# Evacuating the feature-major projection sums from PSUM, with the hi and lo activation halves combined on the way out

A Trainium2 kernel in Tile, reviewed for correctness before it was run.

## The reference

~~~python
import math
import jax, jax.numpy as jnp
from jax import lax
import numpy as np
D_MODEL = 1024
BATCH = 1
SEQ = 256
DEPTH = 2
MEM_LEN = 256
CHUNK = 64
Q_BLOCK = 128
ROPE_THETA = 10000.0
EPS = 1e-6
NEG_BIG = -1e30
DIFF_HEADS = 8
DIFF_HD = 64
DIFF_VD = 2 * DIFF_HD
DIFF_W = DIFF_HEADS * DIFF_VD
LRU_W = D_MODEL
LRU_BLOCKS = 8
LRU_BW = LRU_W // LRU_BLOCKS
CONV_W = 4
RG_C = 8.0
XATTN_HEADS = 4
XATTN_HD = D_MODEL // XATTN_HEADS
XATTN_W = XATTN_HEADS * XATTN_HD
N_BRANCH = 3
D_FF = 4 * D_MODEL
IN_SPLITS = (
    2 * DIFF_HEADS * DIFF_HD,
    2 * DIFF_HEADS * DIFF_HD,
    DIFF_W,
    LRU_W,
    LRU_W,
    XATTN_W,
    N_BRANCH * D_MODEL,
)
N_IN = sum(IN_SPLITS)
kernel_name = 'hybrid_diffattn_rglru_memxattn_gated'
def rms_norm(x, g):
    xf = x.astype(jnp.float32)
    y = xf * lax.rsqrt(jnp.mean(xf * xf, axis=-1, keepdims=True) + EPS)
    return (y * g.astype(jnp.float32)).astype(x.dtype)
def in_projection(h, w):
    outs = []
    start = 0
    for n in IN_SPLITS:
        outs.append(h @ w[:, start:start + n])
        start += n
    return outs
def rope_tables(seq_len):
    half = DIFF_HD // 2
    pos = jnp.arange(seq_len, dtype=jnp.float32)
    inv = 1.0 / (ROPE_THETA ** (jnp.arange(half, dtype=jnp.float32) / half))
    ang = pos[:, None] * inv[None, :]
    return jnp.cos(ang), jnp.sin(ang)
def apply_rope(t, cos, sin):
    half = DIFF_HD // 2
    c = cos[:, None, None, :]
    s = sin[:, None, None, :]
    tf = t.astype(jnp.float32)
    t1, t2 = tf[..., :half], tf[..., half:]
    return jnp.concatenate([t1 * c - t2 * s, t2 * c + t1 * s], axis=-1).astype(t.dtype)
def diff_attention(q, k, v, lam, subln_g, lam_init):
    B, S = q.shape[0], q.shape[1]
    nq = S // Q_BLOCK
    scale = DIFF_HD ** -0.5
    qt = q.transpose(3, 0, 2, 1, 4)
    kt = k.transpose(3, 0, 2, 1, 4)
    k1, k2 = kt[0], kt[1]
    vt = v.transpose(0, 2, 1, 3)
    qblocks = qt.reshape(2, B, DIFF_HEADS, nq, Q_BLOCK, DIFF_HD).transpose(3, 0, 1, 2, 4, 5)
    key_chunk = jnp.arange(S) // CHUNK
    def block(args):
        qb, idx = args
        q_chunk = (idx * Q_BLOCK + jnp.arange(Q_BLOCK)) // CHUNK
        mask = key_chunk[None, :] <= q_chunk[:, None]
        s1 = jnp.einsum('bhqd,bhkd->bhqk', qb[0], k1).astype(jnp.float32) * scale
        s2 = jnp.einsum('bhqd,bhkd->bhqk', qb[1], k2).astype(jnp.float32) * scale
        p1 = jax.nn.softmax(jnp.where(mask, s1, NEG_BIG), axis=-1)
        p2 = jax.nn.softmax(jnp.where(mask, s2, NEG_BIG), axis=-1)
        p = p1 - lam * p2
        return jnp.einsum('bhqk,bhkv->bhqv', p.astype(vt.dtype), vt)
    out = lax.map(block, (qblocks, jnp.arange(nq)))
    out = out.transpose(1, 0, 3, 2, 4).reshape(B, S, DIFF_HEADS, DIFF_VD)
    out = rms_norm(out, subln_g) * (1.0 - lam_init)
    return out.reshape(B, S, DIFF_W)
def causal_conv(x, w, b):
    S = x.shape[1]
    xp = jnp.pad(x, ((0, 0), (CONV_W - 1, 0), (0, 0)))
    y = xp[:, 0:S] * w[0]
    for t in range(1, CONV_W):
        y = y + xp[:, t:t + S] * w[t]
    return y + b
def rg_lru(x, wa, ba, wi, bi, lam):
    B, S, W = x.shape
    xf = x.astype(jnp.float32)
    xb = xf.reshape(B, S, LRU_BLOCKS, LRU_BW)
    r = jax.nn.sigmoid(jnp.einsum('bsnc,ncd->bsnd', xb, wa.astype(jnp.float32)).reshape(B, S, W)
                       + ba.astype(jnp.float32))
    i = jax.nn.sigmoid(jnp.einsum('bsnc,ncd->bsnd', xb, wi.astype(jnp.float32)).reshape(B, S, W)
                       + bi.astype(jnp.float32))
    log_a = -RG_C * r * jax.nn.softplus(-lam.astype(jnp.float32))
    a = jnp.exp(log_a)
    u = jnp.sqrt(-jnp.expm1(2.0 * log_a)) * (i * xf)
    def combine(left, right):
        a_l, u_l = left
        a_r, u_r = right
        return a_l * a_r, a_r * u_l + u_r
    _, hs = lax.associative_scan(combine, (a, u), axis=1)
    return hs.astype(x.dtype)
def memory_attention(zq, mem, g_mem, w_kv):
    B, S = zq.shape[0], zq.shape[1]
    M = mem.shape[1]
    q = zq.reshape(B, S, XATTN_HEADS, XATTN_HD)
    kv = (rms_norm(mem, g_mem) @ w_kv).reshape(B, M, 2, XATTN_HEADS, XATTN_HD)
    s = jnp.einsum('bshd,bmhd->bhsm', q, kv[:, :, 0]).astype(jnp.float32) * (XATTN_HD ** -0.5)
    p = jax.nn.softmax(s, axis=-1)
    o = jnp.einsum('bhsm,bmhd->bshd', p.astype(q.dtype), kv[:, :, 1])
    return o.reshape(B, S, XATTN_W)
def setup_inputs(seed: int = 0) -> dict:
    key = jax.random.key(seed)
    ks = iter(jax.random.split(key, 40))
    f32 = jnp.float32
    def nrm(shape, scale):
        return jax.random.normal(next(ks), shape, f32) * scale
    def gain(shape):
        return 1.0 + 0.05 * jax.random.normal(next(ks), shape, f32)
    x = jax.random.normal(next(ks), (BATCH, SEQ, D_MODEL), f32)
    mem = jax.random.normal(next(ks), (BATCH, MEM_LEN, D_MODEL), f32)
    u = jax.random.uniform(next(ks), (DEPTH, LRU_W), f32, minval=0.9, maxval=0.999)
    a0 = u ** (1.0 / RG_C)
    rg_lambda = jnp.log(a0) - jnp.log1p(-a0)
    return {
        'x': x,
        'mem': mem,
        'norm_mix_pre': gain((DEPTH, D_MODEL)),
        'norm_mix_post': gain((DEPTH, D_MODEL)),
        'norm_mlp_pre': gain((DEPTH, D_MODEL)),
        'norm_mlp_post': gain((DEPTH, D_MODEL)),
        'norm_mem': gain((DEPTH, D_MODEL)),
        'w_in': nrm((DEPTH, D_MODEL, N_IN), D_MODEL ** -0.5),
        'b_gate': nrm((DEPTH, N_BRANCH, D_MODEL), 0.1),
        'lambda_q1': nrm((DEPTH, DIFF_HD), 0.1),
        'lambda_k1': nrm((DEPTH, DIFF_HD), 0.1),
        'lambda_q2': nrm((DEPTH, DIFF_HD), 0.1),
        'lambda_k2': nrm((DEPTH, DIFF_HD), 0.1),
        'diff_subln': gain((DEPTH, DIFF_VD)),
        'conv_w': nrm((DEPTH, CONV_W, LRU_W), CONV_W ** -0.5),
        'conv_b': nrm((DEPTH, LRU_W), 0.02),
        'rg_wa': nrm((DEPTH, LRU_BLOCKS, LRU_BW, LRU_BW), LRU_BW ** -0.5),
        'rg_ba': nrm((DEPTH, LRU_W), 0.1),
        'rg_wi': nrm((DEPTH, LRU_BLOCKS, LRU_BW, LRU_BW), LRU_BW ** -0.5),
        'rg_bi': nrm((DEPTH, LRU_W), 0.1),
        'rg_lambda': rg_lambda,
        'w_kv_mem': nrm((DEPTH, D_MODEL, 2 * XATTN_W), D_MODEL ** -0.5),
        'w_proj_attn': nrm((DEPTH, DIFF_W, D_MODEL), DIFF_W ** -0.5),
        'w_proj_lru': nrm((DEPTH, LRU_W, D_MODEL), LRU_W ** -0.5),
        'w_proj_mem': nrm((DEPTH, XATTN_W, D_MODEL), XATTN_W ** -0.5),
        'w_out': nrm((DEPTH, D_MODEL, D_MODEL), D_MODEL ** -0.5),
        'w_mlp_up': nrm((DEPTH, D_MODEL, D_FF), D_MODEL ** -0.5),
        'w_mlp_down': nrm((DEPTH, D_FF, D_MODEL), D_FF ** -0.5),
    }
def reference(x, mem, norm_mix_pre, norm_mix_post, norm_mlp_pre, norm_mlp_post, norm_mem,
              w_in, b_gate, lambda_q1, lambda_k1, lambda_q2, lambda_k2, diff_subln,
              conv_w, conv_b, rg_wa, rg_ba, rg_wi, rg_bi, rg_lambda, w_kv_mem,
              w_proj_attn, w_proj_lru, w_proj_mem, w_out, w_mlp_up, w_mlp_down):
    B, S, _ = x.shape
    cos, sin = rope_tables(S)
    for l in range(DEPTH):
        h = rms_norm(x, norm_mix_pre[l])
        zq, zk, zv, zx, zy, zxq, zg = in_projection(h, w_in[l])
        q = apply_rope(zq.reshape(B, S, DIFF_HEADS, 2, DIFF_HD), cos, sin)
        k = apply_rope(zk.reshape(B, S, DIFF_HEADS, 2, DIFF_HD), cos, sin)
        v = zv.reshape(B, S, DIFF_HEADS, DIFF_VD)
        lam_init = 0.8 - 0.6 * math.exp(-0.3 * l)
        lam = (jnp.exp(jnp.sum(lambda_q1[l].astype(jnp.float32) * lambda_k1[l].astype(jnp.float32)))
               - jnp.exp(jnp.sum(lambda_q2[l].astype(jnp.float32) * lambda_k2[l].astype(jnp.float32)))
               + lam_init)
        y_attn = diff_attention(q, k, v, lam, diff_subln[l], lam_init)
        xc = causal_conv(zx, conv_w[l], conv_b[l])
        y_lru = rg_lru(xc, rg_wa[l], rg_ba[l], rg_wi[l], rg_bi[l], rg_lambda[l]) * jax.nn.gelu(zy)
        y_mem = memory_attention(zxq, mem, norm_mem[l], w_kv_mem[l])
        gates = jax.nn.sigmoid(zg.reshape(B, S, N_BRANCH, D_MODEL) + b_gate[l])
        merged = (gates[:, :, 0] * (y_attn @ w_proj_attn[l])
                  + gates[:, :, 1] * (y_lru @ w_proj_lru[l])
                  + gates[:, :, 2] * (y_mem @ w_proj_mem[l]))
        x = x + rms_norm(merged @ w_out[l], norm_mix_post[l])
        h = rms_norm(x, norm_mlp_pre[l])
        a = jax.nn.relu(h @ w_mlp_up[l])
        x = x + rms_norm((a * a) @ w_mlp_down[l], norm_mlp_post[l])
    return x
_drawn_inputs = setup_inputs
def setup_inputs(seed=0):
    import zlib
    import numpy as np
    out = dict(_drawn_inputs(seed))
    spreads = {}
    factors = {'norm_mem': 6.607,
     'lambda_k1': 13.75,
     'rg_ba': 28.264,
     'rg_bi': 13.903,
     'diff_subln': 5.463,
     'conv_b': 4.204,
     'lambda_q2': 8.0,
     'lambda_k2': 8.0,
     'rg_wa': 2.879}
    for name, (base, spread) in spreads.items():
        noise = np.random.default_rng([zlib.crc32(name.encode()), seed]).standard_normal(out[name].shape)
        drawn = base * np.exp(spread * noise) if base else spread * noise
        out[name] = __import__('jax').numpy.asarray(drawn.astype(out[name].dtype))
    for name, factor in factors.items():
        out[name] = (out[name] * factor).astype(out[name].dtype)
    return out
~~~

## The kernel before

This version passed the check below.

~~~python
import math
from contextlib import ExitStack, nullcontext
import concourse.bass as bass
import concourse.tile as tile
from concourse import mybir
from concourse._compat import with_exitstack
from concourse.masks import make_identity
F32 = mybir.dt.float32
F32R = mybir.dt.float32r
I32 = mybir.dt.int32
AF = mybir.ActivationFunctionType
ALU = mybir.AluOpType
AX = mybir.AxisListType
DEPTH = 2
D = 1024
S = 256
HEADS = 8
XH = 4
EPS = 1e-6
NEG_BIG = -1e30
RG_C = 8.0
P_MIX, P_MLP, P_MEM, P_CONV, P_CB, P_BA, P_BI, P_LAM, P_BG = 0, 1, 2, 3, 7, 8, 9, 10, 11
NVEC = 14
AHEAD = 5
def layer_plan(l):
    out = []
    if l == 0:
        out += kv_plan(0)
    out += [("xq", j) for j in range(4)]
    out += [("x", j) for j in range(4)]
    out += [("rg", 0)]
    out += [("y", j) for j in range(4)]
    for nm in "qkv":
        out += [(nm, j) for j in range(4)]
    for b, pj in ((2, "pm"), (1, "pl"), (0, "pa")):
        for j in range(4):
            out += [("g%d" % b, j), (pj, j)]
    out += [("wo", j) for j in range(4)]
    return out
def kv_plan(l):
    return [("mk", j) for j in range(4)] + [("mv", j) for j in range(4)]
def full_plan():
    out = []
    for l in range(DEPTH):
        out += [(l,) + c for c in layer_plan(l)]
        if l + 1 < DEPTH:
            out += [(l + 1,) + c for c in kv_plan(l + 1)[:4]]
        out += [(l, "up", j) for j in range(16)]
        out += [(l, "dn", j) for j in range(16)]
        if l + 1 < DEPTH:
            out += [(l + 1,) + c for c in kv_plan(l + 1)[4:]]
    return out
@with_exitstack
def trunk(ctx, tc, x_in, xt_in, mem_in, memt_in, w_in, par_in, lamv_in, post_in, rope_in, out):
    nc = tc.nc
    act, dve, pe, pool = nc.scalar, nc.vector, nc.tensor, nc.gpsimd
    const = ctx.enter_context(tc.tile_pool(name="const", bufs=1))
    p_raw = ctx.enter_context(tc.tile_pool(name="raw", bufs=3))
    p_hl = ctx.enter_context(tc.tile_pool(name="hl", bufs=5))
    p_pair = ctx.enter_context(tc.tile_pool(name="pair", bufs=6))
    p_tmp = ctx.enter_context(tc.tile_pool(name="tmp", bufs=9))
    p_sm = ctx.enter_context(tc.tile_pool(name="sm", bufs=4))
    ps_acc = ctx.enter_context(tc.tile_pool(name="psacc", bufs=2, space=bass.MemoryType.PSUM))
    ps_sc = ctx.enter_context(tc.tile_pool(name="pssc", bufs=1, space=bass.MemoryType.PSUM))
    ps_at = ctx.enter_context(tc.tile_pool(name="psat", bufs=2, space=bass.MemoryType.PSUM))
    def pair(name):
        return p_pair.tile([128, 4096], F32R, tag="pair", name=name)
    def hi(t):
        return t[:, 0:2048]
    def lo(t):
        return t[:, 2048:4096]
    def hl(t):
        return t.rearrange("p (s k n) -> p s k n", s=2, k=8)
    def duo(name):
        t = p_pair.tile([128, 4096], F32, tag="pair", name=name)
        return t[:, 0:2048], t[:, 2048:4096]
    def a8(name):
        return duo(name)[0]
    def f8(t):
        return t.rearrange("p (k n) -> p k n", k=8)
    def tmp(name, dt=F32):
        return p_tmp.tile([128, 512], dt, tag="tmp", name=name)
    def sm(name, n):
        return p_sm.tile([128, n], F32, tag="sm_" + name, name=name)
    def sc():
        return ps_sc.tile([128, 1024], F32, tag="sc", name="sc")
    def acc():
        return ps_acc.tile([128, 2, 512], F32, tag="acc", name="acc")
    def acc_tok():
        a = acc()
        return [a[:, t, :] for t in range(2)]
    def at():
        return ps_at.tile([128, 512], F32, tag="at", name="at")
    ident = const.tile([128, 128], F32, name="ident")
    make_identity(nc, ident)
    ones = const.tile([128, 128], F32, name="ones")
    dve.memset(ones, 1.0)
    par_all = const.tile([128, DEPTH * NVEC * 8 + DEPTH], F32, name="par")
    nc.sync.dma_start(out=par_all, in_=par_in)
    par = par_all[:, 0:DEPTH * NVEC * 8].rearrange("p (l v k) -> p l v k", l=DEPTH, v=NVEC)
    subln = par_all[:, DEPTH * NVEC * 8:DEPTH * NVEC * 8 + DEPTH]
    rope = const.tile([128, 2, 256], F32, name="rope")
    lamv = tmp("lamv").rearrange("p (l c d) -> p l c d", l=DEPTH, c=4)
    xt = const.tile([128, 2, 1024], F32, name="xt")
    mem_t = {}
    def load_memt(l):
        t = mem_t[l] = a8("mem")
        n = 4 if l == 0 else 1
        for i in range(n):
            sl = slice(i * 2048 // n, (i + 1) * 2048 // n)
            nc.sync.dma_start(out=t[:, sl], in_=memt_in[:, sl])
            yield
    def load_rows(dst, src):
        for i in range(2):
            nc.sync.dma_start(out=dst[:, i, :], in_=src[i * 128:(i + 1) * 128, :])
    plan = full_plan()
    state = {"dma": 0, "split": 0, "use": 0, "side": [], "ahead": AHEAD, "hold": None}
    raw_t, hl_t = {}, {}
    def issue_dma(i):
        if plan[i][1] == "rg":
            t = a8("rgw")
        else:
            t = p_raw.tile([128, 2048], F32, tag="raw", name="raw")
        if i > 0:
            nc.sync.dma_start(out=t, in_=w_in[i])
        raw_t[i] = t
        return t
    def issue_split(u):
        i, half = divmod(u, 2)
        if plan[i][1] == "rg":
            hl_t[u] = raw_t[i]
            return
        r = raw_t[i][:, half * 1024:(half + 1) * 1024]
        h = p_hl.tile([128, 1024], F32R, tag="wh", name="wh")
        l = p_hl.tile([128, 1024], F32R, tag="wl", name="wl")
        for sl in ((slice(0, 512), slice(512, 1024)) if u == 0 else (slice(0, 1024),)):
            act.copy(h[:, sl], r[:, sl])
            with tc.issue_after(state["hold"]) if state["hold"] is not None else nullcontext():
                dve.tensor_tensor(l[:, sl], r[:, sl], h[:, sl].bitcast(F32), op=ALU.subtract)
        hl_t[u] = (h, l)
    def weights(l, name, j, half):
        u = state["use"]
        i = u // 2
        assert plan[i] == (l, name, j) and u % 2 == half, (plan[i], (l, name, j, half))
        while state["dma"] < min(i + 4, len(plan)):
            issue_dma(state["dma"])
            state["dma"] += 1
        while state["split"] < min(u + state["ahead"], 2 * len(plan)):
            issue_split(state["split"])
            state["split"] += 1
        state["use"] += 1
        return hl_t.pop(u)
    def after():
        return tc.issue_after(state["mm"].ins)
    def side(gen, every=1):
        job = {"gen": gen, "every": every, "n": 0}
        state["side"].append(job)
        return job
    def step(job):
        with after():
            try:
                next(job["gen"])
            except StopIteration:
                state["side"].remove(job)
    def tick():
        for job in list(state["side"]):
            job["n"] += 1
            if job["n"] > 0 and job["n"] % job["every"] == 0:
                step(job)
    def flush(job):
        while job in state["side"]:
            step(job)
    def split_to(hi, lo, src, scale=None):
        if scale is None:
            act.copy(hi, src)
            dve.tensor_tensor(lo, src, hi.bitcast(F32), op=ALU.subtract)
        else:
            act.activation(out=hi, in_=src, func=AF.Copy, scale=scale)
            dve.scalar_tensor_tensor(lo, src, scale, hi.bitcast(F32), op0=ALU.mult, op1=ALU.subtract)
    def mm_feat(key, a):
        ps = acc()
        av = hl(a)
        for j in range(2):
            wh, wl = (f8(t) for t in weights(*key, j))
            o = ps[:, j, :]
            for k in range(8):
                pe.matmul(o.rearrange("p (s n) -> p s n", s=2), wh[:, k, :], av[:, :, k, :], start=(k == 0), stop=False)
                state["mm"] = pe.matmul(o[:, 0:256], wl[:, k, :], av[:, 0, k, :], start=False, stop=(k == 7))
            if j == 0:
                tick()
        z = tmp("z")
        dve.tensor_copy(two(z), ps[:, :, 0:256])
        dve.tensor_tensor(two(z), two(z), ps[:, :, 256:512], op=ALU.add)
        return z
    def mm_tok(pss, key, a_of, first, last, apart=False):
        def part(half, t, w):
            wh, wl = (a.rearrange("p (k n) -> p k n", k=2) for a in w)
            sl = slice(t * 128, (t + 1) * 128)
            for k in range(2):
                ah, al = a_of(2 * half + k)
                pe.matmul(pss[t], ah[:, sl], wh[:, k, :], start=(first and half == 0 and k == 0), stop=False)
                pe.matmul(pss[t], ah[:, sl], wl[:, k, :], start=False, stop=False)
                m = pe.matmul(pss[t], al[:, sl], wh[:, k, :], start=False, stop=(last and half == 1 and k == 1))
                state["mm"] = m
        if apart:
            ws = [weights(*key, half) for half in range(2)]
            for t in range(2):
                for half in range(2):
                    part(half, t, ws[half])
            return
        for half in range(2):
            w = weights(*key, half)
            for t in range(2):
                part(half, t, w)
            if half == 0:
                tick()
    def parts(a, k):
        return hl(a)[:, 0, k, :], hl(a)[:, 1, k, :]
    def rsqrt(ss, n, mul):
        v = sm("nv", n)
        dve.tensor_scalar(v, ss, mul, EPS, op0=ALU.mult, op1=ALU.add)
        y = sm("ny", n)
        a = sm("na", n)
        dve.tensor_scalar(y.bitcast(I32), v.bitcast(I32), 1, None, op0=ALU.logical_shift_right)
        dve.tensor_scalar(y.bitcast(I32), y.bitcast(I32), -1, 0x5F3759DF, op0=ALU.mult, op1=ALU.add)
        for _ in range(3):
            dve.tensor_tensor(a, y, y, op=ALU.mult)
            dve.scalar_tensor_tensor(a, a, -0.5, v, op0=ALU.mult, op1=ALU.mult)
            dve.scalar_tensor_tensor(y, a, 1.5, y, op0=ALU.add, op1=ALU.mult)
        return y
    def rsqrt2(v):
        n = v.shape[1]
        y, a = sm("ry", n), sm("ra", n)
        act.activation(out=y, in_=v, func=AF.Sqrt)
        dve.reciprocal(y, y)
        dve.tensor_tensor(a, y, y, op=ALU.mult)
        dve.scalar_tensor_tensor(a, a, -0.5, v, op0=ALU.mult, op1=ALU.mult)
        dve.scalar_tensor_tensor(y, a, 1.5, y, op0=ALU.add, op1=ALU.mult)
        return y
    def transposed(src, gain, a):
        for j in range(4):
            ps = at()
            for i in range(2):
                for t in range(2):
                    f = 2 * j + i
                    pe.transpose(ps[:, i * 256 + t * 128:i * 256 + (t + 1) * 128], src[:, t, f * 128:(f + 1) * 128], ident)
            for i in range(2):
                f = 2 * j + i
                split_to(hl(a)[:, 0, f, :], hl(a)[:, 1, f, :], ps[:, i * 256:(i + 1) * 256], gain[:, f:f + 1])
            yield
    def rms(src, junk):
        ss = sm("ss", 2)
        for t in range(2):
            act.activation(out=junk[:, t, :], in_=src[:, t, :], func=AF.Square, scale=1.0 / 32,
                           accum_out=ss[:, t:t + 1])
        dve.tensor_scalar(ss, ss, EPS, None, op0=ALU.add)
        return rsqrt2(ss)
    def normed(src):
        hat = a8("hat").rearrange("p (t n) -> p t n", t=2)
        r = rms(src, hat)
        dve.tensor_scalar(hat[:, 0, :], src[:, 0, :], r[:, 0:1], None, op0=ALU.mult)
        act.activation(out=hat[:, 1, :], in_=src[:, 1, :], func=AF.Copy, scale=r[:, 1:2])
        return hat
    def row_of(r, row):
        ps = at()
        for t in range(2):
            dg = p_sm.tile([128, 128], F32, tag="diag", name="diag", bufs=1)
            dve.tensor_scalar(dg, ident, r[:, t:t + 1], None, op0=ALU.mult)
            pe.matmul(ps[:, t * 128:(t + 1) * 128], ones, dg, start=True, stop=True)
        act.copy(row, ps[:, 0:256])
    def rows2(row):
        return row.unsqueeze(1).to_broadcast([128, 2, 256])
    def two(ap):
        return ap.rearrange("p (i n) -> p i n", i=2)
    def post_begin(l, which):
        gb, yg = duo("post")
        gb = gb[:, 0:1024]
        act.dma_start(out=gb, in_=post_in[2 * l + which].partition_broadcast(128))
        return gb, sm("ss4", 4), yg.rearrange("p (n t m) -> p n t m", n=2, t=2)
    def post_half(st, n, pss):
        gb, ss4, yg = st
        with tc.high_priority():
            for t in range(2):
                j = tmp("junk")
                act.activation(out=j, in_=pss[t], func=AF.Square, scale=1.0 / 32,
                               accum_out=ss4[:, 2 * n + t:2 * n + t + 1])
                if (n, t) == (1, 1):
                    continue
                dve.tensor_tensor(yg[:, n, t, :], pss[t], gb[:, n * 512:(n + 1) * 512], op=ALU.mult)
            if n == 0:
                act.activation(out=sm("early", 1), in_=ss4[:, 0:1], func=AF.Sqrt)
    def post_end(st, ps):
        gb, ss4, yg = st
        with tc.high_priority():
            for t in range(2):
                ss = sm("ssp", 1)
                dve.scalar_tensor_tensor(ss, ss4[:, t:t + 1], EPS, ss4[:, 2 + t:3 + t], op0=ALU.add, op1=ALU.add)
                r = rsqrt2(ss)
                for n in range(2):
                    sl = slice(n * 512, (n + 1) * 512)
                    if (n, t) == (1, 1):
                        dve.tensor_tensor(yg[:, n, t, :], ps, gb[:, sl], op=ALU.mult)
                    m = dve.scalar_tensor_tensor(xt[:, t, sl], yg[:, n, t, :], r, xt[:, t, sl], op0=ALU.mult,
                                                 op1=ALU.add)
        return m.ins
    npar = DEPTH * 8
    hbi = const.tile([128, DEPTH, 8], F32, name="hbi")
    hbg = const.tile([128, DEPTH, 3, 8], F32, name="hbg")
    csp = const.tile([128, DEPTH, 8], F32, name="csp")
    ncsp = const.tile([128, DEPTH, 8], F32, name="ncsp")
    sgain = const.tile([128, DEPTH], F32, name="sgain")
    lam = const.tile([128, DEPTH], F32, name="lam")
    def params():
        dve.tensor_scalar(hbi, par[:, :, P_BI, :], 0.5, None, op0=ALU.mult)
        dve.tensor_scalar(hbg, par[:, :, P_BG:P_BG + 3, :], 0.5, None, op0=ALU.mult)
        lm = par[:, :, P_LAM, :]
        e = sm("spe", npar).rearrange("p (l k) -> p l k", l=DEPTH)
        s = sm("sps", npar).rearrange("p (l k) -> p l k", l=DEPTH)
        q = sm("spq", npar).rearrange("p (l k) -> p l k", l=DEPTH)
        o = sm("spo", npar).rearrange("p (l k) -> p l k", l=DEPTH)
        act.activation(out=e, in_=lm, func=AF.Abs)
        act.activation(out=e, in_=e, func=AF.Exp, scale=-1.0)
        dve.tensor_scalar(s, e, 2.0, None, op0=ALU.add)
        dve.reciprocal(s, s)
        dve.tensor_tensor(s, s, e, op=ALU.mult)
        dve.tensor_tensor(q, s, s, op=ALU.mult)
        dve.tensor_scalar(o, q, 1.0 / 13, 1.0 / 11, op0=ALU.mult, op1=ALU.add)
        for d in (9, 7, 5, 3, 1):
            dve.tensor_tensor(o, o, q, op=ALU.mult)
            dve.tensor_scalar(o, o, 1.0 / d, None, op0=ALU.add)
        dve.tensor_tensor(o, o, s, op=ALU.mult)
        dve.tensor_scalar(e, lm, -1.0, 0.0, op0=ALU.mult, op1=ALU.max)
        dve.scalar_tensor_tensor(o, o, 2.0, e, op0=ALU.mult, op1=ALU.add)
        dve.tensor_scalar(csp, o, RG_C, None, op0=ALU.mult)
        dve.tensor_scalar(ncsp, o, -RG_C, None, op0=ALU.mult)
        pr = tmp("lampr")[:, 0:DEPTH * 128].rearrange("p (l c d) -> p l c d", l=DEPTH, c=2)
        dve.tensor_tensor(pr, lamv[:, :, 0:2, :], lamv[:, :, 2:4, :], op=ALU.mult)
        sv = sm("lams", DEPTH * 2)
        dve.tensor_reduce(sv, pr.rearrange("p l c d -> p (l c) d"), axis=AX.X, op=ALU.add)
        act.activation(out=sv, in_=sv, func=AF.Exp)
        for l in range(DEPTH):
            li = 0.8 - 0.6 * math.exp(-0.3 * l)
            dve.tensor_tensor(lam[:, l:l + 1], sv[:, 2 * l:2 * l + 1], sv[:, 2 * l + 1:2 * l + 2], op=ALU.subtract)
            dve.tensor_scalar(lam[:, l:l + 1], lam[:, l:l + 1], li, None, op0=ALU.add)
            dve.tensor_scalar(sgain[:, l:l + 1], subln[:, l:l + 1], 1.0 - li, None, op0=ALU.mult)
    kmem, vmem, mhat = {}, {}, {}
    mrow = const.tile([128, 256], F32, name="mrow")
    mr = const.tile([128, 2], F32, name="mr")
    def mem_rms():
        t, j = (a.rearrange("p (t n) -> p t n", t=2) for a in duo("memr"))
        load_rows(t, mem_in)
        dve.tensor_copy(mr, rms(t, j))
    def gained(src, gain, name):
        a = hl(pair(name))
        for f in range(8):
            split_to(a[:, 0, f, :], a[:, 1, f, :], f8(src)[:, f, :], gain[:, f:f + 1])
        return a.rearrange("p s k n -> p (s k n)")
    def mem_gained(l):
        mhat[l] = gained(mem_t.pop(l), par[:, l, P_MEM, :], "mh")
    def mem_keys(l, hook=None):
        ka = pair("ka")
        pend = []
        for j in range(4):
            ps = mm_feat((l, "mk", j), mhat[l])
            pend.append((j, ps))
            if hook:
                hook(j)
            if j > 0:
                for i, p in pend:
                    sl = slice(i * 512, (i + 1) * 512)
                    k = tmp("k")
                    dve.tensor_tensor(two(k), two(p), rows2(mrow), op=ALU.mult)
                    split_to(hi(ka)[:, sl], lo(ka)[:, sl], k)
                pend = []
            tick()
        kmem[l] = ka
    def mem_values(l, hook=None):
        va = pair("vm")
        m = mhat.pop(l)
        for n in range(2):
            pss = acc_tok()
            for c in range(2):
                mm_tok(pss, (l, "mv", 2 * n + c), lambda k: parts(m, 4 * c + k), c == 0, c == 1)
                if hook:
                    hook(2 * n + c)
                if c == 0:
                    tick()
            for t in range(2):
                sl = slice(t * 1024 + n * 512, t * 1024 + (n + 1) * 512)
                split_to(hi(va)[:, sl], lo(va)[:, sl], pss[t], mr[:, t:t + 1])
            tick()
        vmem[l] = va
    def xattn(l, xq, ym):
        q, k_ = hl(xq), hl(kmem.pop(l))
        vm = vmem.pop(l)
        vh, vl = (t.rearrange("p (t n) -> p t n", t=2) for t in (hi(vm), lo(vm)))
        yh, yl = hi(ym), lo(ym)
        es, phs = {}, {}
        def scores(h):
            ps = at()
            for t in range(2):
                o = ps[:, t * 256:(t + 1) * 256]
                ts = slice(t * 128, (t + 1) * 128)
                n = 0
                for k in (2 * h, 2 * h + 1):
                    for a, b in ((0, 0), (0, 1), (1, 0)):
                        pe.matmul(o, q[:, a, k, ts], k_[:, b, k, :], start=(n == 0), stop=(n == 5))
                        n += 1
            nm = sm("xnm", 2)
            dve.tensor_reduce(nm, two(ps), axis=AX.X, op=ALU.max, negate=True)
            e = es[h] = tmp("xe")
            s = sm("xs", 2)
            for t in range(2):
                act.activation(out=e[:, t * 256:(t + 1) * 256], in_=ps[:, t * 256:(t + 1) * 256], func=AF.Exp,
                               bias=nm[:, t:t + 1], accum_out=s[:, t:t + 1])
            r = sm("xr", 2)
            dve.reciprocal(r, s)
            for t in range(2):
                dve.tensor_scalar(e[:, t * 256:(t + 1) * 256], e[:, t * 256:(t + 1) * 256], r[:, t:t + 1], None,
                                  op0=ALU.mult)
        def flip(h):
            e = es.pop(h)
            pt = at()
            for m in range(2):
                for t in range(2):
                    pe.transpose(pt[:, m * 256 + t * 128:m * 256 + (t + 1) * 128],
                                 e[:, t * 256 + m * 128:t * 256 + (m + 1) * 128], ident)
            phs[h] = (tmp("xph", F32R), tmp("xpl", F32R))
            split_to(*phs[h], pt)
        def values(h):
            ph, pl = phs.pop(h)
            po = at()
            for i in range(2):
                o = po[:, i * 256:(i + 1) * 256]
                fs = slice((2 * h + i) * 128, (2 * h + i + 1) * 128)
                n = 0
                for m in range(2):
                    ms = slice(m * 256, (m + 1) * 256)
                    for a, b in ((vh, ph), (vh, pl), (vl, ph)):
                        pe.matmul(o, a[:, m, fs], b[:, ms], start=(n == 0), stop=(n == 5))
                        n += 1
            sl = slice(h * 512, (h + 1) * 512)
            split_to(yh[:, sl], yl[:, sl], po)
        for i in range(XH + 2):
            if i < XH:
                scores(i)
                yield
            if i >= 2:
                values(i - 2)
            if 1 <= i <= XH:
                flip(i - 1)
            yield
    def conv(l, j, ps, xc):
        for i in range(2):
            f = 2 * j + i
            o = f8(xc)[:, f, :]
            z = ps[:, i * 256:(i + 1) * 256]
            cw = [par[:, l, P_CONV + c, f:f + 1] for c in range(4)]
            act.activation(out=o, in_=z, func=AF.Identity, scale=cw[3], bias=par[:, l, P_CB, f:f + 1])
            for c in (2, 1, 0):
                d = 3 - c
                dve.scalar_tensor_tensor(o[:, d:], z[:, 0:S - d], cw[c], o[:, d:], op0=ALU.mult, op1=ALU.add)
    def gelu2(ps, g):
        q = tmp("gq")
        act.activation(out=q, in_=ps, func=AF.Square, scale=math.sqrt(0.044715))
        dve.scalar_tensor_tensor(q, q, 1.0, ps, op0=ALU.add, op1=ALU.mult)
        act.activation(out=q, in_=q, func=AF.Tanh, scale=math.sqrt(2.0 / math.pi))
        dve.scalar_tensor_tensor(g, q, 1.0, ps, op0=ALU.add, op1=ALU.mult)
    def lru(l, xc, rgw, g2, done):
        wv = rgw.rearrange("p (c n d) -> p c n d", c=2, n=8)
        xv = f8(xc)
        av, tv = duo("lru")
        for j in range(4):
            sl = slice(j * 512, (j + 1) * 512)
            ti, xs = tv[:, sl], xc[:, sl]
            def gate(c):
                ps = at()
                for i in range(2):
                    f = 2 * j + i
                    pe.matmul(ps[:, i * 256:(i + 1) * 256], wv[:, c, f, :], xv[:, f, :], start=True, stop=True)
                return ps
            za, zi = gate(0), gate(1)
            for i in range(2):
                f = 2 * j + i
                act.activation(out=f8(tv)[:, f, :], in_=zi[:, i * 256:(i + 1) * 256], func=AF.Tanh, scale=0.5,
                               bias=hbi[:, l, f:f + 1])
            dve.scalar_tensor_tensor(ti, ti, 1.0, xs, op0=ALU.add, op1=ALU.mult)
            for i in range(2):
                f = 2 * j + i
                dve.tensor_scalar(f8(xc)[:, f, :], za[:, i * 256:(i + 1) * 256], par[:, l, P_BA, f:f + 1], -44.0,
                                  op0=ALU.add, op1=ALU.max)
            act.activation(out=xs, in_=xs, func=AF.Exp, scale=-1.0)
            yield
        act.activation(out=xc, in_=xc, func=AF.Ln, bias=1.0)
        yield
        for j in range(4):
            sl = slice(j * 512, (j + 1) * 512)
            a, xs = av[:, sl], xc[:, sl]
            act.activation(out=xs, in_=xs, func=AF.Exp, scale=-1.0)
            e = tmp("lE")
            for i in range(2):
                f = 2 * j + i
                act.activation(out=f8(av)[:, f, :], in_=f8(xc)[:, f, :], func=AF.Exp, scale=ncsp[:, l, f:f + 1])
                act.activation(out=e[:, i * 256:(i + 1) * 256], in_=f8(xc)[:, f, :], func=AF.Tanh,
                               scale=csp[:, l, f:f + 1])
            act.activation(out=xs, in_=a, func=AF.Square)
            dve.scalar_tensor_tensor(xs, xs, 1.0, e, op0=ALU.add, op1=ALU.mult)
            yield
        act.activation(out=xc, in_=xc, func=AF.Sqrt, scale=0.25)
        yield
        for j in range(4):
            sl = slice(j * 512, (j + 1) * 512)
            dve.tensor_tensor(tv[:, sl], tv[:, sl], xc[:, sl], op=ALU.mult)
        dve.memset(f8(av)[:, :, 0:1], 0.0)
        yield
        dve.tensor_tensor_scan(xc, av, tv, 0.0, op0=ALU.mult, op1=ALU.add)
        yield
        ylr = done["y"] = pair("ylr")
        for j in range(4):
            sl = slice(j * 512, (j + 1) * 512)
            dve.scalar_tensor_tensor(xc[:, sl], xc[:, sl], 0.5, g2[:, sl], op0=ALU.mult, op1=ALU.mult)
            split_to(hi(ylr)[:, sl], lo(ylr)[:, sl], xc[:, sl])
            yield
    def rotary(scale, j, ps, r):
        z = two(ps)
        cs, sn = rope[:, 0, :], rope[:, 1, :]
        m1, m2 = tmp("rp1"), tmp("rp2")
        dve.scalar_tensor_tensor(two(m1), z, scale, rows2(cs), op0=ALU.mult, op1=ALU.mult)
        dve.scalar_tensor_tensor(m2[:, 0:256], ps[:, 256:512], -scale, sn, op0=ALU.mult, op1=ALU.mult)
        dve.scalar_tensor_tensor(m2[:, 256:512], ps[:, 0:256], scale, sn, op0=ALU.mult, op1=ALU.mult)
        dve.tensor_tensor(r.rearrange("p (i j n) -> p i j n", i=2, j=4)[:, :, j, :], two(m1), two(m2), op=ALU.add)
    def by_head(r, dst):
        rv = r.rearrange("p (i j n) -> p i j n", i=2, j=4)
        dv = dst.rearrange("p (j s n) -> p j s n", j=4, s=2)
        for hh in range(2):
            for c in range(2):
                for i in range(2):
                    g = 2 * hh + c
                    nc.sync.dma_start(out=dv[64 * c + 32 * i:64 * c + 32 * i + 32, :, hh, :],
                                      in_=rv[32 * g:32 * g + 32, i, :, :])
    def attn(l, qT, kT, va, done):
        qv, kv = f8(qT), f8(kT)
        vv = va.rearrange("p (t n) -> p t n", t=2)
        pbs, pts, os = {}, {}, {}
        def scores(h):
            pbs[h] = []
            ps = sc().rearrange("p (c n) -> p c n", c=2)
            for b in range(2):
                nk = 128 * (b + 1)
                sv = ps[:, :, 128 * b:128 * b + nk]
                for c in range(2):
                    cs = slice(64 * c, 64 * c + 64)
                    pe.matmul(sv[:, c, :], qv[cs, h, b * 128:(b + 1) * 128], kv[cs, h, 0:nk], start=True, stop=True)
            for b in range(2):
                nk = 128 * (b + 1)
                sv = ps[:, :, 128 * b:128 * b + nk]
                dve.memset(sv[0:64, :, nk - 64:nk], NEG_BIG)
                nm = sm("anm", 2)
                dve.tensor_reduce(nm, sv, axis=AX.X, op=ALU.max, negate=True)
                e = tmp("ae")
                ss = sm("as", 2)
                for c in range(2):
                    act.activation(out=e[:, c * nk:(c + 1) * nk], in_=sv[:, c, :], func=AF.Exp, bias=nm[:, c:c + 1],
                                   accum_out=ss[:, c:c + 1])
                r = sm("ar", 2)
                dve.reciprocal(r, ss)
                dve.tensor_scalar(e[:, nk:2 * nk], e[:, nk:2 * nk], r[:, 1:2], lam[:, l:l + 1], op0=ALU.mult,
                                  op1=ALU.mult)
                dve.scalar_tensor_tensor(e[:, 0:nk], e[:, 0:nk], r[:, 0:1], e[:, nk:2 * nk], op0=ALU.mult,
                                         op1=ALU.subtract)
                pbs[h].append(e)
        def flip(h):
            pb = pbs.pop(h)
            pt = at()
            pe.transpose(pt[:, 0:128], pb[0][:, 0:128], ident)
            pe.transpose(pt[:, 128:256], pb[1][:, 0:128], ident)
            pe.transpose(pt[:, 256:384], pb[1][:, 128:256], ident)
            pts[h] = p_tmp.tile([128, 384], F32, tag="pT", name="pT", bufs=6)
            act.copy(pts[h], pt[:, 0:384])
        def values(g, b):
            po = at()
            for i in range(4):
                h = 4 * g + i
                for m in range(b + 1):
                    c0 = 128 * (b + m)
                    pe.matmul(po[:, i * 128:(i + 1) * 128], pts[h][:, c0:c0 + 128], vv[:, m, h * 128:(h + 1) * 128],
                              start=(m == 0), stop=(m == b))
            sq = tmp("asq")
            act.activation(out=sq, in_=po, func=AF.Square)
            ss = sm("ass", 4)
            dve.tensor_reduce(ss, sq.rearrange("p (h d) -> p h d", h=4), axis=AX.X, op=ALU.add)
            r = rsqrt(ss, 4, 1.0 / 128)
            o = os[g, b] = tmp("ao")
            dve.tensor_tensor(o.rearrange("p (h d) -> p h d", h=4), po.rearrange("p (h d) -> p h d", h=4),
                              r.unsqueeze(2).to_broadcast([128, 4, 128]), op=ALU.mult)
        def back(g, b):
            o = os.pop((g, b))
            pt = at()
            for i in range(4):
                pe.transpose(pt[:, i * 128:(i + 1) * 128], o[:, i * 128:(i + 1) * 128], ident)
            if "y" not in done:
                done["y"] = pair("ya")
            y = hl(done["y"])[:, :, 4 * g:4 * g + 4, b * 128:(b + 1) * 128]
            split_to(y[:, 0], y[:, 1],
                     pt.rearrange("p (h t) -> p h t", h=4), sgain[:, l:l + 1])
        for i in range(15):
            if i < HEADS:
                scores(i)
            if 2 <= i <= HEADS + 1:
                flip(i - 2)
            yield
            for g in range(2):
                for b in range(2):
                    if i == 4 * g + 9 + b:
                        back(g, b)
                    if i == 4 * g + 6 + b:
                        values(g, b)
            yield
    ld = load_memt(0)
    w0 = issue_dma(0)
    def load_w0(a, b):
        nc.sync.dma_start(out=w0[:, a:b], in_=w_in[0, :, a:b])
    next(ld)
    load_w0(0, 512)
    next(ld)
    load_w0(512, 1024)
    for _ in ld:
        pass
    load_w0(1024, 2048)
    state["dma"] = 1
    issue_split(0)
    state["split"] = 1
    mem_gained(0)
    def start_rows(j):
        if j == 0:
            mem_rms()
        if j == 1:
            with after():
                row_of(mr, mrow)
    mem_keys(0, start_rows)
    nc.sync.dma_start(out=lamv, in_=lamv_in.partition_broadcast(128))
    nc.sync.dma_start(out=rope, in_=rope_in)
    load_rows(xt, x_in)
    xf, xj = duo("xf")
    nc.sync.dma_start(out=xf, in_=xt_in)
    params()
    xrow = p_sm.tile([128, 256], F32, tag="hrow", name="hrow", bufs=1)
    xr = rms(xt, xj.rearrange("p (t n) -> p t n", t=2))
    hx = pair("hx")
    def start_h(j):
        if j == 1:
            with after():
                row_of(xr, xrow)
            for i in range(4):
                sl = slice(i * 512, (i + 1) * 512)
                dve.tensor_tensor(two(xf[:, sl]), two(xf[:, sl]), rows2(xrow), op=ALU.mult)
            for f in range(8):
                split_to(*parts(hx, f), f8(xf)[:, f, :], par[:, 0, P_MIX, f:f + 1])
    mem_values(0, start_h)
    for l in range(DEPTH):
        if l > 0:
            hat = normed(xt)
            hx = pair("hx")
            job = side(transposed(hat, par[:, l, P_MIX, :], hx))
            job["n"] = -3
            mem_values(l)
            flush(job)
        xq = pair("xq")
        for j in range(4):
            ps = mm_feat((l, "xq", j), hx)
            sl = slice(j * 512, (j + 1) * 512)
            split_to(hi(xq)[:, sl], lo(xq)[:, sl], ps, (D // XH) ** -0.5)
            tick()
        ym = xq
        j_x = side(xattn(l, xq, ym))
        xc, g2 = duo("xcg")
        for j in range(4):
            ps = mm_feat((l, "x", j), hx)
            conv(l, j, ps, xc)
            tick()
        weights(l, "rg", 0, 0)
        rgw = weights(l, "rg", 0, 1)
        ylr = {}
        j_l = side(lru(l, xc, rgw, g2, ylr), 2)
        for j in range(4):
            ps = mm_feat((l, "y", j), hx)
            gelu2(ps, g2[:, j * 512:(j + 1) * 512])
            tick()
        flush(j_x)
        qT, kT = duo("qkT")
        va, mg = duo("vmg")
        rq, rk = duo("rqk")
        for nm, scale, dst, r in (("q", 0.125, qT, rq), ("k", 1.0, kT, rk)):
            for j in range(4):
                ps = mm_feat((l, nm, j), hx)
                rotary(scale, j, ps, r)
                tick()
            by_head(r, dst)
        for n in range(2):
            pss = acc_tok()
            for c in range(2):
                mm_tok(pss, (l, "v", 2 * n + c), lambda k: parts(hx, 4 * c + k), c == 0, c == 1)
                tick()
            for t in range(2):
                act.copy(va[:, t * 1024 + n * 512:t * 1024 + (n + 1) * 512], pss[t])
        ya = {}
        j_a = side(attn(l, qT, kT, va, ya))
        for b, pj, yb in ((2, "pm", {"y": ym}), (1, "pl", ylr), (0, "pa", ya)):
            if b == 1:
                flush(j_l)
            if b == 0:
                mp = pair("mp")
            for j in range(4):
                sl = slice(j * 512, (j + 1) * 512)
                ps = mm_feat((l, "g%d" % b, j), hx)
                th = tmp("th")
                for i in range(2):
                    f = 2 * j + i
                    act.activation(out=th[:, i * 256:(i + 1) * 256], in_=ps[:, i * 256:(i + 1) * 256], func=AF.Tanh,
                                   scale=0.5, bias=hbg[:, l, b, f:f + 1])
                tick()
                if b == 0:
                    flush(j_a)
                ps = mm_feat((l, pj, j), yb["y"])
                if b == 2:
                    dve.scalar_tensor_tensor(mg[:, sl], th, 1.0, ps, op0=ALU.add, op1=ALU.mult)
                else:
                    dve.scalar_tensor_tensor(th, th, 1.0, ps, op0=ALU.add, op1=ALU.mult)
                    dve.tensor_tensor(mg[:, sl], mg[:, sl], th, op=ALU.add)
                if b == 0:
                    split_to(hi(mp)[:, sl], lo(mp)[:, sl], mg[:, sl], 0.5)
                tick()
        if l + 1 < DEPTH:
            for _ in load_memt(l + 1):
                pass
            mem_gained(l + 1)
        st = post_begin(l, 0)
        for n in range(2):
            pss = acc_tok()
            for c in range(2):
                if l + 1 == DEPTH and n == 1 and c == 1:
                    state["ahead"] = 3
                mm_tok(pss, (l, "wo", 2 * n + c), lambda k: parts(mp, 4 * c + k), c == 0, c == 1,
                       n == 1 and c == 1)
            post_half(st, n, pss)
        done = post_end(st, pss[1])
        state["hold"] = done if l + 1 == DEPTH else None
        state["ahead"] = AHEAD
        hx = pair("hx")
        hrow = p_sm.tile([128, 256], F32, tag="hrow", name="hrow", bufs=1)
        job = side(transposed(xt, par[:, l, P_MLP, :], hx))
        if l + 1 == DEPTH:
            with tc.high_priority():
                flush(job)
        hr = rms(xt, a8("xj").rearrange("p (t n) -> p t n", t=2))
        if l + 1 < DEPTH:
            job["n"] = -3
            mem_keys(l + 1)
            flush(job)
        sqs = [pair("sq") for _ in range(4)]
        pend = []
        for j in range(16):
            ps = mm_feat((l, "up", j), hx)
            pend.append((j, ps))
            state["hold"] = None
            if j == 1:
                with after():
                    row_of(hr, hrow)
            if j > 0:
                for i, p in pend:
                    r = tmp("r")
                    dve.scalar_tensor_tensor(two(r), two(p), 0.0, rows2(hrow), op0=ALU.max, op1=ALU.mult)
                    act.activation(out=r, in_=r, func=AF.Square)
                    sl = slice((i % 4) * 512, (i % 4 + 1) * 512)
                    split_to(hi(sqs[i // 4])[:, sl], lo(sqs[i // 4])[:, sl], r)
                pend = []
        st = post_begin(l, 1)
        for n in range(2):
            pss = acc_tok()
            for c in range(8):
                def a_of(k):
                    f = 4 * c + k
                    return parts(sqs[f // 8], f % 8)
                mm_tok(pss, (l, "dn", 8 * n + c), a_of, c == 0, c == 7, n == 1 and c == 7)
            post_half(st, n, pss)
        post_end(st, pss[1])
    for t in range(2):
        for n in range(2):
            sl = slice(n * 512, (n + 1) * 512)
            nc.sync.dma_start(out=out[t * 128:(t + 1) * 128, sl], in_=xt[:, t, sl])
W_IN_COLS = {"q": 0, "k": 1024, "v": 2048, "x": 3072, "y": 4096, "xq": 5120, "g0": 6144, "g1": 7168, "g2": 8192}
def pack(np, inp):
    plan = full_plan()
    w = np.empty((len(plan), 128, 2048), np.float32)
    proj = {"pm": "w_proj_mem", "pl": "w_proj_lru", "pa": "w_proj_attn", "up": "w_mlp_up"}
    tok = {"wo": "w_out", "dn": "w_mlp_down"}
    def feat_chunk(m, c0):
        return m[:, c0:c0 + 256].reshape(8, 128, 2, 128).transpose(1, 2, 0, 3).reshape(128, 2048)
    def feat_rows(m):
        return np.ascontiguousarray(m.T.reshape(8, 128, S).transpose(1, 0, 2).reshape(128, 8 * S))
    def tok_chunk(m, c0, k0):
        return m[k0:k0 + 512, c0:c0 + 512].reshape(4, 128, 512).transpose(1, 0, 2).reshape(128, 2048)
    for i, (l, nm, j) in enumerate(plan):
        if nm == "rg":
            for c, key in enumerate(("rg_wa", "rg_wi")):
                w[i, :, c * 1024:(c + 1) * 1024] = inp[key][l].transpose(1, 0, 2).reshape(128, 1024)
        elif nm == "v":
            w[i] = tok_chunk(inp["w_in"][l], W_IN_COLS[nm] + 512 * (j // 2), 512 * (j % 2))
        elif nm in ("q", "k"):
            c0 = W_IN_COLS[nm] + 256 * j
            halves = inp["w_in"][l][:, c0:c0 + 256].reshape(D, 4, 2, 32).transpose(0, 2, 1, 3).reshape(D, 256)
            w[i] = feat_chunk(halves, 0)
        elif nm in W_IN_COLS:
            w[i] = feat_chunk(inp["w_in"][l], W_IN_COLS[nm] + 256 * j)
        elif nm == "mk":
            w[i] = feat_chunk(inp["w_kv_mem"][l], 256 * j)
        elif nm == "mv":
            w[i] = tok_chunk(inp["w_kv_mem"][l], 1024 + 512 * (j // 2), 512 * (j % 2))
        elif nm in proj:
            w[i] = feat_chunk(inp[proj[nm]][l], 256 * j)
        else:
            m = inp[tok[nm]][l]
            nk = m.shape[0] // 512
            w[i] = tok_chunk(m, 512 * (j // nk), 512 * (j % nk))
    par = np.empty((128, DEPTH * NVEC * 8 + DEPTH), np.float32)
    for l in range(DEPTH):
        vec = [inp["norm_mix_pre"][l], inp["norm_mlp_pre"][l], inp["norm_mem"][l]]
        vec += [inp["conv_w"][l, c] for c in range(4)]
        vec += [inp["conv_b"][l], inp["rg_ba"][l], inp["rg_bi"][l], inp["rg_lambda"][l]]
        vec += [inp["b_gate"][l, b] for b in range(3)]
        for v, a in enumerate(vec):
            c0 = (l * NVEC + v) * 8
            par[:, c0:c0 + 8] = a.reshape(8, 128).T
        par[:, DEPTH * NVEC * 8 + l] = inp["diff_subln"][l]
    lamv = np.stack([np.stack([inp[k][l] for k in ("lambda_q1", "lambda_q2", "lambda_k1", "lambda_k2")])
                     for l in range(DEPTH)]).astype(np.float32)
    post = np.stack([inp[k][l] for l in range(DEPTH) for k in ("norm_mix_post", "norm_mlp_post")])
    pos = np.arange(S, dtype=np.float32)
    inv = (1.0 / (np.float32(10000.0) ** (np.arange(32, dtype=np.float32) / np.float32(32)))).astype(np.float32)
    ang = (pos[:, None] * inv[None, :]).astype(np.float32)
    rope = np.stack([np.tile(np.cos(ang).T, (4, 1)), np.tile(np.sin(ang).T, (4, 1))], 1).astype(np.float32)
    return {
        "x": np.ascontiguousarray(inp["x"][0]),
        "xt": feat_rows(inp["x"][0]),
        "mem": np.ascontiguousarray(inp["mem"][0]),
        "memt": feat_rows(inp["mem"][0]),
        "w": w,
        "par": par,
        "lamv": lamv,
        "post": np.ascontiguousarray(post),
        "rope": np.ascontiguousarray(rope),
    }
def kernel(**inputs):
    import numpy as _np
    import concourse.bacc as _bacc
    import concourse.tile as _tile
    from concourse import mybir as _mybir
    from concourse.bass_utils import run_bass_kernel_spmd as _run
    arrays = pack(_np, {k: _np.asarray(v) for k, v in inputs.items()})
    nc = _bacc.Bacc("TRN2", target_bir_lowering=False, num_devices=1)
    args, feed = [], {}
    for name, a in arrays.items():
        feed["in_" + name] = a
        args.append(nc.dram_tensor("in_" + name, a.shape, _mybir.dt.from_np(a.dtype), kind="ExternalInput").ap())
    args.append(nc.dram_tensor("out_0", (S, D), F32, kind="ExternalOutput").ap())
    with _tile.TileContext(nc) as tc:
        trunk(tc, *args)
    r = _run(nc, [feed], core_ids=[0])
    return r.results[0]["out_0"].reshape(1, S, D)
~~~

## The change

`mm_feat` builds each projection in split precision. Columns 0:256 of each accumulator bank collect both weight parts times the high activations, and columns 256:512 collect the high weights times the low activations. The change combines the two column ranges in a single VectorE add that writes the SBUF tile `z` directly, where a copy followed by an in-place add was used before. This halves the VectorE instruction count at each evacuation, shortens the path to the consumers of `z`, and frees the accumulator sooner.

~~~diff
--- before.py
+++ after.py
@@ -188,10 +188,9 @@
                 state["mm"] = pe.matmul(o[:, 0:256], wl[:, k, :], av[:, 0, k, :], start=False, stop=(k == 7))
             if j == 0:
                 tick()
         z = tmp("z")
-        dve.tensor_copy(two(z), ps[:, :, 0:256])
-        dve.tensor_tensor(two(z), two(z), ps[:, :, 256:512], op=ALU.add)
+        dve.tensor_tensor(two(z), ps[:, :, 0:256], ps[:, :, 256:512], op=ALU.add)
         return z
     def mm_tok(pss, key, a_of, first, last, apart=False):
         def part(half, t, w):
             wh, wl = (a.rearrange("p (k n) -> p k n", k=2) for a in w)
~~~

## The check

The check is the build for the chip, then a run in the instruction-level simulator with its race detector on. The run must end, and the outputs must be finite and agree with the reference within bounds. The ways it can end:

A. it passes
B. a data race: two accesses to the same memory (SBUF, PSUM or DRAM) that nothing orders, a PSUM bank conflict among them
C. a semaphore race: a wait that different increments can meet, or an increment or clear that is not ordered with a wait and can change what the wait sees
D. deadlock or hang: instructions wait on each other for ever, whether the build finds the cycle, the simulator stops, or the run times out
E. NaN or inf turns up in an output or on the way
F. wrong values: finite, but they differ from the reference by more than the check allows
G. a read of memory that was never written or still holds another tile's data, or an access out of bounds
H. the build refuses the kernel: no space, an operand or instruction that the hardware rules do not allow, or a check of the builder such as low-precision accumulation
I. the chip stops the program with an error

## The review, before the run

**Highest risk: operand sources of the new add.** The only changed instruction is `dve.tensor_tensor(two(z), ps[:, :, 0:256], ps[:, :, 256:512], op=ALU.add)`. Here `ps` is `acc()`, a `[128, 2, 512]` F32 tile from `ps_acc`, which is a PSUM pool. Both tensor inputs of one VectorE instruction therefore come from PSUM.

The Trainium skill's "PSUM — Partial Sum Buffer" allows at most one tensor input from PSUM per VectorE instruction, and says the silicon reads a second one as zeros without reporting an error. Pointer scalars are exempt, but neither input here is one.

The removed pair obeyed the rule. `tensor_copy` had one PSUM input, and the add read `two(z)` from SBUF plus one PSUM range.

**Does the rest of the kernel keep to one PSUM tensor input?** It does.
- `post_half` multiplies `pss[t]` (PSUM) by `gb` (SBUF).
- `split_to` subtracts an SBUF `hi` from a source that may be PSUM.
- `values` in `attn` multiplies `po` (PSUM) by `r` (SBUF).
- `conv`, `gelu2` and `rotary` receive `z`, which is in SBUF.

The passing version therefore gives no evidence that two PSUM operands are accepted.

**What would follow if it were let through.** With the second input read as zeros, `z` would hold `wh·ah + wl·ah` and lose `wh·al`. That result is finite and wrong by about the rounding of the F32R high part. It would affect 64 `mm_feat` calls per layer (mk 4, xq 4, x 4, y 4, q 4, k 4, gates 12, branch projections 12, up 16), or 128 in all. The size may or may not exceed the bounds. A simulator that reads both operands faithfully would give the old values. Both outcomes require the builder to accept a forbidden operand pair, and the first call, `mm_feat((0, "mk", 0), …)`, already meets it.

**Order and races.** Safe. The add reads both banks of `ps` after the `stop=(k == 7)` matmuls of both `j` trips, and Tile tracks that dependence. Only VectorE reads this tile, and no manual semaphore is involved.

**PSUM space and reuse.** Safe. `psacc` takes 2×2 banks, `pssc` takes 2 and `psat` takes 2, which makes all 8. The accumulator has one reader fewer, so its release is only simpler.

**Accumulation flags.** Unchanged. `start=(k == 0)` covers all 512 columns of the bank. Later `wl` matmuls add into columns 0:256, and each `j` has its own bank.

**Shapes and dtypes.** `two(z)` is `[128, 2, 256]`, and both PSUM slices are `[128, 2, 256]` with a row step of 512. All are F32, and the starts are aligned to the element.

**Uninitialised reads.** Safe. Columns 256:512 are written by the `av[:, :, k, :]` matmul with s=1, and columns 0:256 with s=0. `z` is fully written by its single writer.

**Slots and deadlock.** `z` still takes one `tmp` slot at its first write, in the same place in program order. The first writer is now the add instead of the copy, at the same queue position, so no new wait cycle appears.

**Numerics.** If both operands were read, the sum would be the same single fp32 add as before. No NaN source is added.

**Least trust:** the two PSUM operands of the add in `mm_feat`. No line of the code closes this suspicion, and the operand rule is static, so a builder or verifier can see it from the tile's memory space. Refusal at build is the likeliest first failure. Silent zeros or a permissive simulator are the alternatives.

A 0.14, B 0.01, C 0.005, D 0.01, E 0.005, F 0.13, G 0.01, H 0.68, I 0.01

Forecast: H.

## The result

The version was refused by the build.

~~~text
AssertionError: tensor_tensor: in0 and in1 cannot both be in PSUM; an instruction reads at most one non-scalar input from PSUM (copy one to SBUF first)
  line 866, in kernel: trunk(tc, *args)
  line 639, in trunk: mem_keys(0, start_rows)
  line 363, in mem_keys: ps = mm_feat((l, "mk", j), mhat[l])
  line 192, in mm_feat: dve.tensor_tensor(two(z), ps[:, :, 0:256], ps[:, :, 256:512], op=ALU.add)
~~~

## The repair

A later version passed the same check. Against the failing version:

~~~diff
--- before.py
+++ after.py
@@ -189,7 +189,8 @@
             if j == 0:
                 tick()
         z = tmp("z")
-        dve.tensor_tensor(two(z), ps[:, :, 0:256], ps[:, :, 256:512], op=ALU.add)
+        act.copy(two(z), ps[:, :, 256:512])
+        dve.tensor_tensor(two(z), two(z), ps[:, :, 0:256], op=ALU.add)
         return z
     def mm_tok(pss, key, a_of, first, last, apart=False):
         def part(half, t, w):
~~~

## Why

The fault is one line in `mm_feat`: `dve.tensor_tensor(two(z), ps[:, :, 0:256], ps[:, :, 256:512], op=ALU.add)`. `ps` comes from `acc()`, which takes a tile from `ps_acc`, and that pool was opened with `space=bass.MemoryType.PSUM`. Both inputs are slices of this tile, so both are PSUM tensor operands. Each is `[128, 2, 256]`, so neither is a per-partition scalar.

The message states the rule that was broken: "in0 and in1 cannot both be in PSUM; an instruction reads at most one non-scalar input from PSUM". It does not matter that the two slices belong to one tile, or that they cover disjoint columns of the same banks. The rule counts tensor inputs by memory space.

The traceback gives the order of events. `trunk` runs its preparation and calls `mem_keys(0, start_rows)`. That call enters its loop and runs `ps = mm_feat((l, "mk", j), mhat[l])`. `mm_feat` emits its matmuls, takes `z = tmp("z")`, and reaches the add.

The add stands under no condition, so the first call to `mm_feat` already fails, with `j` equal to 0. The assertion is raised while the instruction is being created. The build got no further, so no simulated run or race check took place for this version.

The version before did the same work in two instructions. `dve.tensor_copy(two(z), ps[:, :, 0:256])` has one PSUM input. `dve.tensor_tensor(two(z), two(z), ps[:, :, 256:512], op=ALU.add)` has one SBUF input and one PSUM input. The copy looks redundant, but it is what brings one operand out of PSUM.

The repair has two lines. In `dve.tensor_tensor(two(z), two(z), ps[:, :, 0:256], op=ALU.add)` the first input is now `z`, a tile from the SBUF pool `p_tmp`, so one PSUM input is left. `act.copy(two(z), ps[:, :, 256:512])` makes that possible by filling `z` first. Both lines are needed: the add alone would read a `z` that nothing had written.

This is a cure and not a silenced check. The forbidden operand pair is gone, and the sum is still the high columns plus the low columns, with every output element a single fp32 add.

Two details of the repair have nothing to do with the fault. The copy runs on ScalarE where the earlier passing version used VectorE, and both forms passed, so the choice of engine is free as far as this check goes. The copy now takes columns 256:512 and the add takes 0:256, the reverse of before; fp32 addition gives the same value either way.

Moving the copy to ScalarE does add a dependence between two engines through `z`. Tile generates that wait from the write and the read of `z`, and the repaired version passed.

The evidence does not settle what the simulator would have computed had the builder accepted the line, nor whether losing the low half would have exceeded the check's bounds. Both are not run. It also shows no timing, so whether the ScalarE copy is faster than the VectorE copy is open.

## On a chip

Yes, if such an instruction reached it: the Trainium skill's "PSUM — Partial Sum Buffer" says trn2 reads the second PSUM tensor input of a VectorE instruction as zeros and reports no error. By the code, `z` would then lose the `ps[:, :, 256:512]` term, the high weights times the low activations, and be finite but less accurate. This kernel was not run on a chip.

## The review in hindsight

The review named the line, the rule and the stage, and its letter was right. The step that decided it was tracing `ps` back through `acc()` to a pool opened in PSUM, and then counting tensor inputs by memory space: "Both tensor inputs of one VectorE instruction therefore come from PSUM."

A second step supported it. The review went through other VectorE instructions that touch PSUM and found that each of those it listed pairs a PSUM input with an SBUF one. It concluded that "The passing version therefore gives no evidence that two PSUM operands are accepted." That closed off the argument that the pattern was already in use. It also predicted the first call, `mm_feat((0, "mk", 0), …)`, which agrees with the traceback.

What it could not know was whether the builder enforces the rule. It had the silicon's behaviour (zeros, no error) and inferred a refusal because the operands' memory space is known when the instruction is built. It left 0.13 on wrong values and 0.14 on a pass for that reason, which is a fair account of the gap.

## What to carry to other kernels

When a change merges a PSUM copy and an add into one VectorE instruction, trace each tensor input to the pool of its tile and count those in PSUM: at most one is allowed, and two slices of the same tile count as two. A copy from PSUM to SBUF that looks redundant may be there to meet this rule. To save VectorE work, the copy can move to ScalarE, as the repair did, but one operand still has to leave PSUM first.
